# A change to a kernel

A Trainium2 kernel in Tile. Each change is traced through the code before it is run; then its result is given, and at the end why.

## The inputs

From the reference program:

~~~python
D_MODEL = 1024
BATCH = 1
SEQ = 512
DEPTH = 2
HEAD_DIM = 64
ATTN_SCALE = HEAD_DIM ** -0.5
ROPE_THETA = 10000.0
Q_BLOCK = 128
NEG_INF = -1e30
NORM_EPS = 1e-6
A_HEADS = D_MODEL // (4 * HEAD_DIM)
A_KV_HEADS = max(1, A_HEADS // 2)
A_WINDOW = 128
B_HEADS = D_MODEL // (4 * HEAD_DIM)
B_KV_HEADS = 1
CMP_STRIDE = 16
CMP_LEN = 2 * CMP_STRIDE
CMP_HIDDEN = 4 * HEAD_DIM
SLC_LEN = 64
SLC_TOPK = 16
NSA_WINDOW = 512
SLC_FORCED_SCORE = 1e9
C_HEAD_DIM = 128
C_HEADS = D_MODEL // (2 * C_HEAD_DIM)
CONV_WIDTH = 4
GDN_CHUNK = 64
D_FF_RAW = -(-8 * D_MODEL // 3)
D_FF = -(-D_FF_RAW // 256) * 256
A_Q = A_HEADS * HEAD_DIM
A_KV = A_KV_HEADS * HEAD_DIM
B_Q = B_HEADS * HEAD_DIM
B_KV = B_KV_HEADS * HEAD_DIM
B_GATES = 3 * B_HEADS
C_QK = C_HEADS * C_HEAD_DIM
MIX_WIDTH = A_Q + B_Q + C_QK
IN_SPLITS = (A_Q, A_KV, A_KV, B_Q, B_KV, B_KV, B_KV, B_KV, B_KV, B_KV, B_GATES, 3 * C_QK, C_QK, C_HEADS, C_HEADS)
IN_WIDTH = sum(IN_SPLITS)
_drawn_inputs = setup_inputs
def setup_inputs(seed: int = 0) -> dict:
    key = jax.random.key(seed)
    ks = jax.random.split(key, 24)
    f32 = jnp.float32
    L, D = DEPTH, D_MODEL
    cmp_in = CMP_LEN * HEAD_DIM
    def nrm(k, shape, scale):
        return jax.random.normal(k, shape, f32) * scale
    dt = jnp.exp(jax.random.uniform(ks[16], (L, C_HEADS), f32, math.log(1e-3), math.log(1e-1)))
    return {
        'x': nrm(ks[0], (BATCH, SEQ, D), 1.0),
        'c': nrm(ks[1], (BATCH, D), 1.0),
        'norm_mix': 1.0 + nrm(ks[2], (L, D), 0.1),
        'norm_ffn': 1.0 + nrm(ks[3], (L, D), 0.1),
        'ada_w': nrm(ks[4], (L, D, 6 * D), 0.5 * D ** -0.5),
        'ada_b': nrm(ks[5], (L, 6 * D), 0.01),
        'w_in': nrm(ks[6], (L, D, IN_WIDTH), D ** -0.5),
        'attn_sinks': nrm(ks[7], (L, A_HEADS), 1.0),
        'cmp_k_w1': nrm(ks[8], (L, cmp_in, CMP_HIDDEN), cmp_in ** -0.5),
        'cmp_k_w2': nrm(ks[9], (L, CMP_HIDDEN, HEAD_DIM), CMP_HIDDEN ** -0.5),
        'cmp_v_w1': nrm(ks[10], (L, cmp_in, CMP_HIDDEN), cmp_in ** -0.5),
        'cmp_v_w2': nrm(ks[11], (L, CMP_HIDDEN, HEAD_DIM), CMP_HIDDEN ** -0.5),
        'cmp_pe_k': nrm(ks[12], (L, CMP_LEN, HEAD_DIM), 0.1),
        'cmp_pe_v': nrm(ks[13], (L, CMP_LEN, HEAD_DIM), 0.1),
        'gdn_conv_w': nrm(ks[14], (L, CONV_WIDTH, 3 * C_QK), CONV_WIDTH ** -0.5),
        'gdn_A_log': jnp.log(jax.random.uniform(ks[15], (L, C_HEADS), f32, 1.0, 16.0)),
        'gdn_dt_bias': dt + jnp.log(-jnp.expm1(-dt)),
        'gdn_norm': 1.0 + nrm(ks[17], (L, C_HEAD_DIM), 0.1),
        'w_out': nrm(ks[18], (L, MIX_WIDTH, D), MIX_WIDTH ** -0.5),
        'w_gate_up': nrm(ks[19], (L, D, 2 * D_FF), D ** -0.5),
        'w_down': nrm(ks[20], (L, D_FF, D), D_FF ** -0.5),
        'final_norm': 1.0 + nrm(ks[21], (D,), 0.1),
    }
def setup_inputs(seed=0):
    import zlib
    import numpy as np
    out = dict(_drawn_inputs(seed))
    spreads = {}
    factors = {'ada_b': 3.952,
     'attn_sinks': 33.305,
     'cmp_k_w1': 5.295,
     'cmp_k_w2': 5.023,
     'cmp_pe_k': 8.0,
     'cmp_pe_v': 8.0,
     'gdn_A_log': 3.808,
     'gdn_norm': 3.222}
    for name, (base, spread) in spreads.items():
        noise = np.random.default_rng([zlib.crc32(name.encode()), seed]).standard_normal(out[name].shape)
        drawn = base * np.exp(spread * noise) if base else spread * noise
        out[name] = jnp.asarray(drawn.astype(out[name].dtype))
    for name, factor in factors.items():
        out[name] = (out[name] * factor).astype(out[name].dtype)
    return out
~~~

## The kernel

This version passes the check below. Parts that the changes do not touch are left out, as marked.

~~~python
from contextlib import ExitStack
import numpy as np
import concourse.bass as bass
import concourse.tile as tile
from concourse import mybir
F32 = mybir.dt.float32
F32R = mybir.dt.float32r
AF = mybir.ActivationFunctionType
OP = mybir.AluOpType
AX = mybir.AxisListType
PSUM = bass.MemoryType.PSUM
D = 1024
S = 512
DEPTH = 2
NK = 8
NB = 4
NH = 4
HD = 64
CD = 128
D_FF = 2816
NF = D_FF // 128
NCMP = 31
CMPW = 32
EPS = 1e-6
NEG = -1e30
SCALE = HD ** -0.5
AQ, AK, AV, BQ, BKC, BKS, BVS, BKW, BVW, CQKV, CZ, CAB = (
    0, 256, 384, 512, 768, 896, 960, 1024, 1088, 1164, 2700, 3212)
_CONST = {}
def _consts():
# ... lines 31 to 62 left out
    at, cols = {}, 0
    for name, a in parts.items():
        at[name] = (cols, a.shape[1])
        cols += a.shape[1]
    return np.ascontiguousarray(np.concatenate(list(parts.values()), axis=1)), at
CONSTS, CONST_AT = _consts()
def trunk(ctx, tc, I, out, dbg=None):
    nc = tc.nc
    V, A, G, T = nc.vector, nc.scalar, nc.gpsimd, nc.tensor
    dbg = dbg or {}
    cp = ctx.enter_context(tc.tile_pool(name="cp", bufs=1))
    xp = ctx.enter_context(tc.tile_pool(name="xp", bufs=1))
    b8 = ctx.enter_context(tc.tile_pool(name="b8", bufs=8))
    wr = ctx.enter_context(tc.tile_pool(name="wr", bufs=2))
    wp = ctx.enter_context(tc.tile_pool(name="wp", bufs=2))
    c8 = ctx.enter_context(tc.tile_pool(name="c8", bufs=1))
    ab = ctx.enter_context(tc.tile_pool(name="ab", bufs=3))
    s2 = ctx.enter_context(tc.tile_pool(name="s2", bufs=16))
    sm = ctx.enter_context(tc.tile_pool(name="sm", bufs=1))
    ps = ctx.enter_context(tc.tile_pool(name="ps", bufs=3, space=PSUM))
    BANKS = dict(mm=2, gd=2, tp=2, po=2)
    def P(tag, name):
        return ps.tile([128, 512], F32, tag=tag, name=name, bufs=BANKS[tag])
    SLOTS = dict(u=6, acc=1, g=4, vn=1, ot=1, st=1, pt=2)
    SLOT_OF = dict(acc="acc", ssq="st", vn="vn", ot="ot", st="st", ptt="pt", ee="pt")
    for n in ("gsq", "dt", "td", "pq", "p64", "osq", "kd"):
        SLOT_OF[n] = "g"
    def S2(name, dt=F32):
        tag = SLOT_OF.get(name, "u")
        return s2.tile([128, 512], dt, tag=tag, name=name, bufs=SLOTS[tag])
    def B8(tag, name, shape=(128, 4, 512), dt=F32):
        n = int(np.prod(shape[1:]))
        t = b8.tile([128, 2048], dt, tag=tag, name=name, bufs=4 if tag == "h" else 1)
        t = t[:, :n]
        if len(shape) == 3:
            t = t.rearrange("p (a b) -> p a b", a=shape[1])
        return t
    def small(name, n, bufs=2):
        return sm.tile([128, n], F32, tag=name, name=name, bufs=bufs)
    def mm(o, l, r, start=True, stop=True):
        return T.matmul(o, l, r, start=start, stop=stop)
    def view4(t):
        return t.rearrange("p (a b) -> p a b", a=4)
    cst = cp.tile([128, CONST_AT["eye16"][0]], F32, name="cst")
    def const(name):
        a, n = CONST_AT[name]
        return cst[:, a:a + n]
    ident, ones = const("ident"), const("ones")
    nv = 113 + 8
    vrow = [S2(f"vrow{l}") for l in range(DEPTH)]
    vcol = [cp.tile([128, nv], F32, name=f"vcol{l}") for l in range(DEPTH)]
    mods = [cp.tile([128, 48], F32, name=f"mods{l}") for l in range(DEPTH)]
    na = [cp.tile([128, 8], F32, name=f"na{i}") for i in range(2 * DEPTH)]
    hsc = cp.tile([128, DEPTH, 12], F32, name="hsc")
    mhalf = cp.tile([128, 32], F32, name="mhalf")
    onesd = cp.tile([128, 2], F32, name="onesd")
    scol = cp.tile([128, 8], F32, name="scol")
    cst_ = [cp.tile([128, 128], F32, name=f"cs{j}") for j in range(2)]
    xws = [cp.tile([128, 8, 32], F32, name=f"xw{j}") for j in range(2)]
    kc = cp.tile([128, 64], F32, name="kc")
    vcb = cp.tile([128, 2, 128], F32, name="vcb")
    for t in cst_ + xws + [kc, vcb]:
        G.memset(t, 0.0)
    def rows(ap, n):
        return ap.rearrange("(r c) -> r c", c=128)[:n]
    nc.sync.dma_start(cst[:, 0:128], I["consts"][:, 0:128])
    nc.sync.dma_start(vrow[0][113:121, :128], rows(I["c"][0], 8))
    def load_vrows(l):
        v = vrow[l]
        nc.sync.dma_start(v[0:8, :128], rows(I["norm_mix"][l], 8))
        nc.sync.dma_start(v[8:16, :128], rows(I["norm_ffn"][l], 8))
        nc.sync.dma_start(v[16:64, :128], rows(I["ada_b"][l], 48))
        nc.sync.dma_start(v[64:112, :128], I["gdn_conv_w"][l].rearrange("w (r c) -> (w r) c", c=128))
        nc.sync.dma_start(v[112:113, :128], rows(I["gdn_norm"][l], 1))
    load_vrows(0)
    xin = [B8(f"q{2 + j}", f"xin{j}", (128, 2, 1024)) for j in range(2)]
    for j in range(2):
        nc.sync.dma_start(xin[j], I["x"][0, 256 * j:256 * j + 256].rearrange("(b p) c -> p b c", p=128))
    V.memset(mhalf, -0.5)
    V.memset(onesd, 1.0 / D)
    def turn_vrows(l, n):
        p = P("tp", "pv")
        T.transpose(p[:, :n], vrow[l][0:n, :128], ident[0:n, 0:n])
        V.tensor_copy(vcol[l][:, :n], p[:, :n])
    turn_vrows(0, 121)
    A.activation(scol, vcol[0][:, 113:121], AF.Silu)
    def ada_raw():
        return wr.tile([128, 4, 512], F32, tag="wraw", name="araw")
    def ada(l, m, halves=(0, 1), tile_=ada_raw, on_pe=False, eng=G):
        for half in halves:
            c0 = m * D + half * 512
            c = m * 8 + half * 4
            if not on_pe:
                acc = S2("acc")
            for piece in range(2):
                raw = tile_()
                nc.sync.dma_start(raw, I["ada_w"][l, piece * 512:piece * 512 + 512, c0:c0 + 512]
                                  .rearrange("(k p) c -> p k c", p=128))
                for kk in range(4):
                    k = piece * 4 + kk
                    if on_pe:
                        if k == 0:
                            p = P("tp", "pada")
                        for j in range(4):
                            mm(p[:, j:j + 1], raw[:, kk, j * 128:j * 128 + 128], scol[:, k:k + 1],
                               start=(k == 0 and j == 0), stop=(k == 7 and j == 3))
                    elif eng is V:
                        if k == 0:
                            V.tensor_scalar(acc, raw[:, kk], scol[:, 0:1], None, op0=OP.mult)
                        else:
                            V.scalar_tensor_tensor(acc, raw[:, kk], scol[:, k:k + 1], acc, op0=OP.mult, op1=OP.add)
                    else:
                        o = acc if k == 0 else raw[:, kk]
                        A.activation(o, raw[:, kk], AF.Copy, scale=scol[:, k:k + 1])
                        if k:
                            G.tensor_tensor(acc, acc, o, op=OP.add)
                yield
            if on_pe:
                V.tensor_add(mods[l][:, c:c + 4], p[:, 0:4], vcol[l][:, 16 + c:20 + c])
            else:
                p = P("tp", "pada")
                for j in range(4):
                    T.transpose(p[:, j * 128:j * 128 + 128], acc[:, j * 128:j * 128 + 128], ident)
                V.tensor_reduce(mods[l][:, c:c + 4], view4(p), axis=AX.X, op=OP.add)
                V.tensor_add(mods[l][:, c:c + 4], mods[l][:, c:c + 4], vcol[l][:, 16 + c:20 + c])
            if m in (1, 4):
                i = 2 * l + (m == 4)
                g = (0 if m == 1 else 8) + half * 4
                V.scalar_tensor_tensor(na[i][:, half * 4:half * 4 + 4], mods[l][:, c:c + 4], 1.0, vcol[l][:, g:g + 4],
                                       op0=OP.add, op1=OP.mult)
    def run(g):
        for _ in g:
            pass
    HALF = (slice(0, 256), slice(256, 512))
    class Norm:
        def __init__(self):
            self.ssq = S2("ssq")
        def add(self, k, sl=slice(0, 512), eng=V):
            if k == 0:
                A.activation(self.ssq[:, sl], xt[k][:, sl], AF.Square)
                return
            sq = S2("sq")
            A.activation(sq[:, sl], xt[k][:, sl], AF.Square)
            eng.tensor_tensor(self.ssq[:, sl], self.ssq[:, sl], sq[:, sl], op=OP.add)
        def finish(self, na_, b_):
            hh, hl = [], []
            for j in range(2):
                hh.append(B8("h", f"hh{j}", dt=F32R))
                hl.append(B8("h", f"hl{j}", dt=F32R))
            for i, sl in enumerate(HALF):
                p = P("tp", "pstat")
                for b in range(2):
                    mm(p[:, b:b + 1], self.ssq[:, i * 256 + b * 128:i * 256 + b * 128 + 128], onesd[:, 0:1])
                ms = small("ms", 2)
                V.tensor_scalar(ms, p[:, 0:2], EPS, None, op0=OP.add)
                rs = small("rs", 2)
                G.tensor_tensor(rs, ms, mhalf[:, 0:2], op=OP.pow)
                pb = P("po", "pbc")[:, 0:256]
                for b in range(2):
                    mm(pb[:, b * 128:b * 128 + 128], rs[:, b:b + 1].to_broadcast([128, 128]), ident)
                for k in range(NK):
                    t = S2("ht")[:, 0:256]
                    o = hh[k // 4][:, k % 4, sl]
                    bk = b_[:, k:k + 1]
                    V.scalar_tensor_tensor(t, xt[k][:, sl], na_[:, k:k + 1], pb, op0=OP.mult, op1=OP.mult)
                    A.activation(o, t, AF.Identity, bias=bk)
                    V.scalar_tensor_tensor(hl[k // 4][:, k % 4, sl], t, bk, o.bitcast(F32), op0=OP.add, op1=OP.subtract)
            return ([hh[k // 4][:, k % 4] for k in range(NK)], [hl[k // 4][:, k % 4] for k in range(NK)])
    xt = [xp.tile([128, 512], F32, name=f"x{k}") for k in range(NK)]
    for k in range(NK):
        p = P("mm", "px")
        for b in range(NB):
            T.transpose(p[:, b * 128:b * 128 + 128], xin[b // 2][:, b % 2, k * 128:k * 128 + 128], ident)
        A.activation(xt[k], p, AF.Copy)
    first = iter([("h", 0), ("h", 1), ("h", 2), ("h", 3), ("q0", 0), ("q1", 0)])
    def first_raw():
        f = next(first, None)
        return ada_raw() if f is None else B8(f[0], "araw")
    for half in range(2):
        for m in (1, 0):
            run(ada(0, m, (half,), first_raw, m == 0, V))
    norm = Norm()
    for k in range(NK):
        norm.add(k, eng=G)
    def raw_piece(w, r0, nk, c0, n):
        raw = wr.tile([128, 2048], F32, tag="wraw", name="wraw")
        v = raw[:, :nk * n].rearrange("p (k c) -> p k c", k=nk)
        nc.sync.dma_start(v, w[r0:r0 + 128 * nk, c0:c0 + n].rearrange("(k p) c -> p k c", p=128))
        return v
    def split(src, to=None):
        nk, n = src.shape[1], src.shape[2]
        if to is not None:
            hi, lo = to[:, 0], to[:, 1]
        else:
            hi, lo = (wp.tile([128, 1024], F32R, tag=t, name=t)[:, :nk * n].rearrange("p (k c) -> p k c", k=nk)
                      for t in ("whi", "wlo"))
        A.activation(hi, src, AF.Copy)
        V.tensor_tensor(lo, src, hi.bitcast(F32), op=OP.subtract)
        return hi, lo
    def product(p, w, r, c0=0, sl=slice(0, 512)):
        (wh, wl), (rh, rl) = w, r
        n = len(rh)
        for k in range(n):
            a, b = wh[:, k, c0:c0 + 128], wl[:, k, c0:c0 + 128]
            mm(p[:, sl], a, rh[k][:, sl], start=(k == 0), stop=False)
            mm(p[:, sl], a, rl[k][:, sl], start=False, stop=False)
            mm(p[:, sl], b, rh[k][:, sl], start=False, stop=(k == n - 1))
    def update(m, p, g, norm_, sl=slice(0, 512)):
        V.scalar_tensor_tensor(xt[m][:, sl], p[:, sl], g, xt[m][:, sl], op0=OP.mult, op1=OP.add)
        if norm_ is not None:
            norm_.add(m, sl)
    def late():
        nc.sync.dma_start(cst[:, 128:], I["consts"][:, 128:CONST_AT["eye16"][0]])
        for l in range(DEPTH):
            for n, name in enumerate(("attn_sinks", "gdn_A_log", "gdn_dt_bias")):
                src = I[name]
                nc.sync.dma_start(hsc[:, l, 4 * n:4 * n + 4], bass.AP(
                    tensor=src.tensor, offset=src.offset + 4 * l, ap=[[0, 128], [1, 4]]))
        load_vrows(1)
        turn_vrows(1, 113)
    def layer(l, side, norm):
        w_in = I["w_in"][l]
        vc, md = vcol[l], mods[l]
        def feed(n=1):
            for _ in range(n):
                next(side, None)
        h = norm.finish(na[2 * l], md[:, 0:8])
        wt = [[], []]
        tl = [(B8("q0", "wth", (128, 7, 276), F32R), B8("q1", "wtl", (128, 7, 276), F32R)),
              (S2("wth7", F32R)[:, :276].unsqueeze(1), S2("wtl7", F32R)[:, :276].unsqueeze(1))]
        for k0, nk, hl_, o0 in ((0, 4, 0, 0), (4, 3, 0, 4), (7, 1, 1, 0)):
            raw = wr.tile([128, 2048], F32, tag="wraw", name="rawt")[:, :nk * 276].rearrange("p (k c) -> p k c", k=nk)
            for c0, n, o in ((AV, 128, 0), (BVS, 64, 128), (BVW, 76, 192), (CAB, 8, 268)):
                nc.sync.dma_start(raw[:, :, o:o + n], w_in[128 * k0:128 * (k0 + nk), c0:c0 + n]
                                  .rearrange("(k p) c -> p k c", p=128))
            hi, lo = (t[:, o0:o0 + nk] for t in tl[hl_])
            A.activation(hi, raw, AF.Copy)
            V.tensor_tensor(lo, raw, hi.bitcast(F32), op=OP.subtract)
            for k in range(nk):
                wt[0].append(hi[:, k])
                wt[1].append(lo[:, k])
        if l == 0:
            late()
        vtok = c8.tile([128, NB, 256], F32, tag="vtok", name="vtok")
        gt = small("gt", 80, 1).rearrange("p (b c) -> p b c", b=4)
        for b in range(NB):
            p = P("mm", "pvt")[:, 0:276]
            bs = slice(b * 128, b * 128 + 128)
            for k in range(NK):
                mm(p, h[0][k][:, bs], wt[0][k], start=(k == 0), stop=False)
                mm(p, h[0][k][:, bs], wt[1][k], start=False, stop=False)
                mm(p, h[1][k][:, bs], wt[0][k], start=False, stop=(k == NK - 1))
            A.activation(vtok[:, b], p[:, 0:256], AF.Copy)
            V.tensor_copy(gt[:, b], p[:, 256:276])
        sg = small("sg", 80, 1).rearrange("p (b c) -> p b c", b=4)
# ... lines 318 to 323 left out
        V.scalar_tensor_tensor(e, xa, -1.0, xa, op0=OP.mult, op1=OP.max)
        A.activation(e, e, AF.Exp, scale=-1.0)
        z = small("spz", 16, 1)
        V.tensor_scalar(z, e, 2.0, None, op0=OP.add)
# ... lines 328 to 335 left out
        V.scalar_tensor_tensor(q, q, 1.0, z, op0=OP.add, op1=OP.mult)
        V.tensor_scalar(xa, xa, 0.0, None, op0=OP.max)
        V.scalar_tensor_tensor(xa, q, 2.0, xa, op0=OP.mult, op1=OP.add)
# ... lines 339 to 351 left out
        ckv = {n: c8.tile([128, NH, S], F32, tag=n, name=n) for n in ("ck", "cq", "cv", "cz")}
        def conv(p, n, hd):
            ti = {"cq": 0, "ck": 4, "cv": 8}[n] + hd
            cw = [vc[:, 64 + 12 * w + ti:65 + 12 * w + ti] for w in range(4)]
            acc = S2("cacc")
            A.activation(acc, p, AF.Identity, scale=cw[3])
            for s in (1, 2, 3):
                V.scalar_tensor_tensor(acc[:, s:], p[:, :S - s], cw[3 - s], acc[:, s:], op0=OP.mult, op1=OP.add)
            if n != "cv":
                A.activation(ckv[n][:, hd], acc, AF.Silu)
                return
            A.activation(acc, acc, AF.Silu)
            p = P("gd", "pt")
            for c in range(NB):
                T.transpose(p[:, c * 128:c * 128 + 128], acc[:, c * 128:c * 128 + 128], ident)
            V.tensor_tensor(ckv[n][:, :, hd * 128:hd * 128 + 128], view4(p),
                            beta[:, :, hd:hd + 1].to_broadcast([128, 4, 128]), op=OP.mult)
        def pair(c0, then):
            raw = raw_piece(w_in, 0, NK, c0, 256)
            for j in range(2):
                w = split(raw[:, :, j * 128:j * 128 + 128])
                p = P("mm", "pj")
                product(p, w, h)
                then(p, j)
        def convs(n, off):
            for j in range(2):
                pair(CQKV + off + 256 * j, lambda p, i: conv(p, n, 2 * j + i))
                feed()
# ... lines 380 to 383 left out
        def turn(src, c):
            p = P("gd", "pt")
            for hd in range(NH):
                T.transpose(p[:, hd * 128:hd * 128 + 128], src[:, hd, c * 128:c * 128 + 128], ident)
            return p
        def sumsq(p, dst, junk):
            A.activation(junk, p, AF.Square)
            V.tensor_reduce(dst, view4(junk), axis=AX.X, op=OP.add)
        for c in range(NB):
            p = turn(ck, c)
            j = S2("gsq")
            sumsq(p, ss[:, 4 * c:4 * c + 4], j)
            p = turn(cq, c)
            j = S2("gsq")
            sumsq(p, ss[:, 16 + 4 * c:20 + 4 * c], j)
        rr = small("rr", 32, 1)
        V.tensor_scalar(ss, ss, EPS, None, op0=OP.add)
# ... lines 401 to 412 left out
        at = B8("q1", "at", (128, 16, 128))
        qk = B8("q2", "qk", (128, 16, 128))
        for c in range(NB):
            cs = slice(c * 128, c * 128 + 128)
            p = P("tp", "pgr")
            for hd in range(NH):
                i = 4 * c + hd
                mm(p[:, hd * 128:hd * 128 + 128], gg[:, i:i + 1].to_broadcast([128, 128]), const("anc"))
            dt_ = S2("dt")
            V.tensor_tensor(view4(dt_), view4(p), const("mband")[:, 0:128].unsqueeze(1).to_broadcast([128, 4, 128]), op=OP.add)
            for hd in range(NH):
# ... lines 424 to 427 left out
            for hd in range(NH):
                i = 4 * c + hd
                mm(p[:, hd * 128:hd * 128 + 128], bneg[:, i:i + 1].to_broadcast([128, 128]), ident)
            ee = S2("ee")
            V.tensor_tensor(ee, p, dt_, op=OP.mult)
            G.tensor_tensor(view4(dt_), view4(dt_), ident.unsqueeze(1).to_broadcast([128, 4, 128]), op=OP.add)
# ... lines 434 to 451 left out
        for r in range(4):
            s = slice(32 * r, 32 * r + 32)
            V.transpose(al[s], at[s, :, s].rearrange("p m i -> p i m").unsqueeze(2).to_broadcast([32, 32, 2, 16]))
        nc.sync.dma_start(lane[:, 1024:1536], I["consts"][:, CONST_AT["eye16"][0]:])
        for j in range(31):
            n = 31 - j
            G.tensor_tensor(pr[:, :n], al[:, j + 1:, j:j + 1].to_broadcast([128, n, 16]),
                            xl[:, j:j + 1].to_broadcast([128, n, 16]), op=OP.mult)
            G.tensor_tensor(xl[:, j + 1:], xl[:, j + 1:], pr[:, :n], op=OP.add)
        td = S2("td").rearrange("p (a b) -> p a b", a=16)
        for r in range(4):
            s = slice(32 * r, 32 * r + 32)
# ... lines 464 to 467 left out
        for a in range(16):
            for b in (0, 64):
                mm(p16[b + 32:b + 64, a], at[b:b + 32, a, b + 32:b + 64], td[b:b + 32, a])
        pq = S2("pq")
        pq16 = pq.rearrange("p (a b) -> p a b", a=16)
        A.activation(pq[32:64], p[32:64], AF.Copy)
        V.tensor_copy(pq[96:128], p[96:128])
        p = P("gd", "pi2")
        p16 = p.rearrange("p (a b) -> p a b", a=16)
        for a in range(16):
            mm(p16[0:32, a], pq16[32:64, a], up[32:64, a, 32:64])
            mm(p16[32:64, a], up[32:64, a, 32:64], pq16[32:64, a])
            mm(p16[64:96, a], pq16[96:128, a], up[96:128, a, 96:128])
        A.activation(up[0:32, :, 32:64], p16[0:32], AF.Copy)
        A.activation(up[64:96, :, 96:128], p16[64:96], AF.Copy)
        t64 = lane.rearrange("p (a b) -> p a b", a=16)[0:64, :, 0:64]
        V.tensor_copy(t64[0:32, :, 0:32], td[0:32])
# ... lines 485 to 488 left out
        for j in range(2):
            p = P("gd", "pi3").rearrange("p (a b) -> p a b", a=8)
            for a in range(8):
                mm(p[64:128, a], at[0:64, 8 * j + a, 64:128], t64[:, 8 * j + a])
            p64[j] = S2("p64").rearrange("p (a b) -> p a b", a=8)
            A.activation(p64[j][64:128], p[64:128], AF.Copy)
        for j in range(2):
            p = P("gd", "pi4").rearrange("p (a b) -> p a b", a=8)
# ... lines 497 to 501 left out
        for c in range(NB):
# ... lines 503 to 505 left out
            if c < NB - 1:
                p = turn(ck, c)
                kd = S2("kd")
                V.tensor_tensor(view4(kd), view4(p), kdc[:, 4 * c:4 * c + 4].unsqueeze(2).to_broadcast([128, 4, 128]),
                                op=OP.mult)
# ... lines 511 to 519 left out
            for hd in range(NH):
                mm(p[:, hs[hd]], up[:, 4 * c + hd], r_[:, hs[hd]])
            vn = S2("vn")
            A.activation(vn, p, AF.Copy)
            ot = S2("ot")
            if c:
                p = P("gd", "pqs")
                for hd in range(NH):
                    mm(p[:, hs[hd]], cq[:, hd, cs], st[:, hs[hd]])
                for hd in range(NH):
                    i = 4 * c + hd
                    A.activation(ot[:, hs[hd]], p[:, hs[hd]], AF.Identity, scale=qsc[:, i:i + 1])
            if c < NB - 1:
                p = P("gd", "psu")
                for hd in range(NH):
                    mm(p[:, hs[hd]], kd[:, hs[hd]], vn[:, hs[hd]])
                if c == 0:
                    st = S2("st")
                    V.tensor_copy(st, p)
                else:
                    for hd in range(NH):
                        i = 4 * c + hd
# ... lines 542 to 546 left out
            for hd in range(NH):
                i = 4 * c + hd
                if c:
                    V.scalar_tensor_tensor(ot[:, hs[hd]], p[:, hs[hd]], rqs[:, i:i + 1], ot[:, hs[hd]],
                                           op0=OP.mult, op1=OP.add)
                else:
                    A.activation(ot[:, hs[hd]], p[:, hs[hd]], AF.Identity, scale=rqs[:, i:i + 1])
            j = S2("osq")
            so = small("so", 4)
            sumsq(ot, so, j)
# ... lines 557 to 563 left out
            V.scalar_tensor_tensor(view4(j), view4(p), vc[:, 112:113], cz[:, :, cs], op0=OP.mult, op1=OP.mult)
            A.activation(och[:, :, cs], view4(j), AF.Copy)
            V.tensor_tensor(ocl[:, :, cs], view4(j), och[:, :, cs].bitcast(F32), op=OP.subtract)
        def rope(p, dst):
            w = S2("sw")
            for r in range(4):
                A.activation(w[32 * r:32 * r + 32], p[32 * (r ^ 1):32 * (r ^ 1) + 32], AF.Copy)
            V.tensor_tensor(dst, p, const("cos"), op=OP.mult)
            G.tensor_tensor(w, w, const("sin"), op=OP.mult)
            V.tensor_add(dst, dst, w)
        def stack_q(src, half, dst):
            a, b = (slice(0, 64), slice(64, 128)) if half == 0 else (slice(64, 128), slice(0, 64))
            A.activation(dst[a], src[a], AF.Copy)
            V.tensor_tensor(dst[b], src[a], dst[a].bitcast(F32), op=OP.subtract)
        def stack_k(src, half, hi, lo):
            a = slice(64 * half, 64 * half + 64)
            for b in (slice(0, 64), slice(64, 128)):
                A.activation(hi[b], src[a], AF.Copy)
            for b in (slice(0, 64), slice(64, 128)):
                V.tensor_tensor(lo[b], src[a], hi[a].bitcast(F32), op=OP.subtract)
        aq, bq, bqr = (ab.tile([128, 2, 512], F32, tag="ab", name=n) for n in ("aq", "bq", "bqr"))
        kk = [c8.tile([128, 512], F32, tag=n, name=n) for n in ("kcv", "ksw")]
        kk.insert(0, None)
        akd = ab.tile([128, 2, 512], F32, tag="ab4", name="akd", bufs=1)
        def single(view, then):
            w = split(view)
            p = P("mm", "pj")
            product(p, w, h)
            then(p)
        raw = raw_piece(w_in, 0, NK, BKC, 256)
        single(raw[:, :, 0:128], lambda p: A.activation(kk[1], p, AF.Copy))
        raw2 = wr.tile([128, 2048], F32, tag="wraw", name="wraw")[:, :1024].rearrange("p (k c) -> p k c", k=8)
        V.tensor_copy(raw2[:, :, 0:64], raw[:, :, 128:192])
        nc.sync.dma_start(raw2[:, :, 64:128], w_in[:, BKW:BKW + 64].rearrange("(k p) c -> p k c", p=128))
        single(raw2, lambda p: rope(p, kk[2]))
        pe = small("pe", 128, 1)
        nc.sync.dma_start(pe[0:32, 0:64], I["cmp_pe_k"][l])
        nc.sync.dma_start(pe[0:32, 64:128], I["cmp_pe_v"][l])
        p = P("tp", "ppe")
        T.transpose(p[:, 0:32], pe[0:32], ident[0:32, 0:32])
        pet = small("pet", 32, 1)
        V.tensor_copy(pet, p[:, 0:32])
        w2 = c8.tile([128, 2, 3, 64], F32, tag="w2", name="w2")
        for j, n in ((0, "cmp_k_w2"), (1, "cmp_k_w2"), (2, "cmp_v_w2")):
            nc.sync.dma_start(w2[:, :, j], I[n][l].rearrange("(k p) c -> p k c", p=128))
        pc = [P("po", "pcmp") for _ in range(2)]
        kv = kk[1]
        for piece in range(4):
            raw = wr.tile([128, 8, 256], F32, tag="wraw", name="craw")
            for j, n in ((0, "cmp_k_w1"), (1, "cmp_v_w1")):
                nc.sync.dma_start(raw[64 * j:64 * j + 64], I[n][l, 512 * piece:512 * piece + 512]
                                  .rearrange("(a d) c -> d a c", d=64))
            xw = xws[piece % 2]
            win = bass.AP(tensor=kv.tensor, offset=kv.offset + 8 * piece, ap=[kv.ap[0], [1, 8], [16, NCMP]])
            V.tensor_tensor(xw[:, :, 0:NCMP], win,
                            pet[:, 8 * piece:8 * piece + 8].unsqueeze(2).to_broadcast([128, 8, NCMP]), op=OP.add)
            for j in range(2):
                for a in range(8):
                    g = 32 * (a % 4)
                    T.matmul(pc[j][g:g + 32, 0:256], xw[64 * j:64 * j + 64, a], raw[64 * j:64 * j + 64, a],
                             start=(piece == 0 and a < 4), stop=(piece == 3 and a >= 4), tile_position=(64 * j, g))
        hc = S2("hc").rearrange("p (a b) -> p a b", a=2)
        p = P("tp", "pct")
        for j in range(2):
            A.activation(hc[:, j], pc[j][:, 0:256], AF.Copy)
            for i in range(2):
                mm(p[:, 64 * i + 32 * j:64 * i + 32 * j + 32], hc[:, j, 128 * i:128 * i + 128], const("sel"))
# ... lines 631 to 644 left out
        def both(p, j):
            A.activation(bq[:, j], p, AF.Copy)
            rope(p, bqr[:, j])
        def rope_k(p):
            t = S2("kr")
            rope(p, t)
            for j in range(2):
                for b in range(2):
                    A.activation(akd[64 * b:64 * b + 64, j], t[64 * j:64 * j + 64], AF.Copy)
        pair(BQ, both)
        pair(AQ, lambda p, j: rope(p, aq[:, j]))
        single(raw_piece(w_in, 0, NK, AK, 128), rope_k)
        def weights_t(pts, nkb):
            p, t = P("tp", "ppt"), S2("ptt")
            res = []
            for pt in pts:
                o = len(res) * nkb
                for kb in range(nkb):
                    T.transpose(p[:, (o + kb) * 128:(o + kb) * 128 + 128], pt[:, kb * 128:kb * 128 + 128], ident)
                res.append(t[:, o * 128:(o + nkb) * 128])
            n = len(pts) * nkb * 128
            A.activation(t[:, :n], p[:, :n], AF.Copy)
            return res
        def attend(score, order, qb, k0, mask, wgt, sink=None):
            n = (qb + 1 - k0) * 128
# ... lines 670 to 672 left out
            for i, hd in enumerate(order):
                if i % pack == 0:
                    pb, tb = P("mm", "psc"), S2("sc")
                p, t = (x[:, i % pack * n:i % pack * n + n] for x in (pb, tb))
                score(p, hd, slice(qb * 128, qb * 128 + 128), slice(k0 * 128, k0 * 128 + n))
                V.tensor_tensor_reduce(t, p, mask[:, mask.shape[1] - n:], 1.0, -3e38, OP.add, OP.max, mx[:, hd:hd + 1])
                pts[hd] = t
            nm = small("nm", 4, 4)
            if sink is not None:
                V.scalar_tensor_tensor(mx, sink, 1.0 / SCALE, mx, op0=OP.mult, op1=OP.max)
            V.tensor_scalar(nm, mx, -SCALE, None, op0=OP.mult)
            for hd in range(NH):
                A.activation(pts[hd], pts[hd], AF.Exp, bias=nm[:, hd:hd + 1], scale=SCALE,
                             accum_out=lsum[:, hd:hd + 1])
            if sink is not None:
                es = small("es", 4, 4)
                V.tensor_add(es, sink, nm)
                A.activation(es, es, AF.Exp)
                V.tensor_add(lsum, lsum, es)
            V.reciprocal(lsum, lsum)
            if wgt is not None:
                V.tensor_mul(lsum, lsum, wgt)
            for hd in range(NH):
                (V, G)[hd % 2].tensor_scalar(pts[hd], pts[hd], lsum[:, hd:hd + 1], None, op0=OP.mult)
            return pts
        def emit_o(po, j0, qb):
            v = po[:, 0:256].rearrange("p (a b) -> p a b", a=2)
            o = (slice(None), slice(j0, j0 + 2), slice(qb * 128, qb * 128 + 128))
            A.activation(abh[o], v, AF.Copy)
            V.tensor_tensor(abl[o], v, abh[o].bitcast(F32), op=OP.subtract)
        def mix_values(po, pts, nkb, val, start, stop):
            for j2 in range(2):
                two = pts[2 * j2:2 * j2 + 2]
                pt = weights_t(two, nkb) if nkb <= 2 else weights_t(two[:1], nkb) + weights_t(two[1:], nkb)
                for j in range(nkb):
                    for i in range(2):
                        mm(po[64 * i:64 * i + 64, 128 * j2:128 * j2 + 128], val(j, 2 * j2 + i),
                           pt[i][:, j * 128:j * 128 + 128],
                           start=(start and j2 == 0 and j == 0), stop=(stop and j2 == 1 and j == nkb - 1))
        bqs, bks, abh, abl = (B8("h", n, dt=F32R) for n in ("bqs", "bks", "abh", "abl"))
        sink = hsc[:, l, 0:4]
        def score_a(p, hd, qs, ks):
            b = slice(64 * (hd % 2), 64 * (hd % 2) + 64)
            mm(p, aq[b, hd // 2, qs], akd[b, hd // 2, ks])
# ... lines 717 to 725 left out
        for j in range(2):
            stack_k(kk[2], j, bks[:, 2 * j], bks[:, 2 * j + 1])
        cm = const("cmask").rearrange("p (b n) -> p b n", b=NB)
        cvd = const("cvalid").rearrange("p (b n) -> p b n", b=NB)
        for qb in range(NB):
# ... lines 731 to 742 left out
            for hd in range(NH):
                A.activation(t4[:, hd], t4[:, hd], AF.Exp, bias=nm[:, hd:hd + 1], scale=SCALE)
            V.tensor_tensor(t4, t4, cvd[:, qb].unsqueeze(1).to_broadcast([128, 4, NCMP]), op=OP.mult)
            V.tensor_reduce(lsum, t4, axis=AX.X, op=OP.add)
# ... lines 747 to 755 left out
                def score_b(p, hd, qs, ks):
                    mm(p, bqs[:, hd, qs], bks[:, 2 * br, ks], stop=False)
                    mm(p, bqs[:, hd, qs], bks[:, 2 * br + 1, ks], start=False)
                pts = attend(score_b, (0, 1, 2, 3), qb, 0, const("mfull"), sg[:, qb, 4 + 4 * br:8 + 4 * br])
                mix_values(po, pts, qb + 1, lambda j, hd: vtok[:, j, 128 + 64 * br:192 + 64 * br], False, br == 1)
            emit_o(po, 2, qb)
            feed()
        oh = [abh[:, j] for j in range(4)] + [och[:, j] for j in range(4)]
        ol = [abl[:, j] for j in range(4)] + [ocl[:, j] for j in range(4)]
        norm = Norm()
        for piece in range(4):
            raw = raw_piece(I["w_out"][l], 0, NK, 256 * piece, 256)
            if piece == 3:
                w = [split(raw[:, :, j * 128:j * 128 + 128]) for j in range(2)]
                for sl in HALF:
                    for j in range(2):
                        p = P(("mm", "gd")[j], "pw")
                        product(p, w[j], (oh, ol), 0, sl)
                        update(6 + j, p, md[:, 22 + j:23 + j], norm, sl)
                break
            for j in range(2):
                m = 2 * piece + j
                p = P(("mm", "gd")[j], "pw")
                product(p, split(raw[:, :, j * 128:j * 128 + 128]), (oh, ol))
                update(m, p, md[:, 16 + m:17 + m], norm)
        return norm
    def ffn(l, side, norm):
        md = mods[l]
        h = norm.finish(na[2 * l + 1], md[:, 24:32])
        wg, wd = I["w_gate_up"][l], I["w_down"][l]
        for g in range(6):
            f0, nt = max(4 * g - 2, 0), 4 if g else 2
            hh, hl = (B8(f"q{g % 2 * 2 + j}", n, dt=F32R) for j, n in ((0, "fh"), (1, "fl")))
            for t0 in range(0, nt, 2):
                rg = raw_piece(wg, 0, NK, (f0 + t0) * 128, 256)
                ru = raw_piece(wg, 0, NK, D_FF + (f0 + t0) * 128, 256)
                for j in range(2):
                    t = t0 + j
                    wgs, wus = split(rg[:, :, j * 128:j * 128 + 128]), split(ru[:, :, j * 128:j * 128 + 128])
                    for sl in HALF if f0 + t == 0 else (slice(0, 512),):
                        pg, pu = P("mm", "pg"), P("gd", "pu")
                        product(pg, wgs, h, 0, sl)
                        product(pu, wus, h, 0, sl)
                        s = S2("sil")[:, sl]
                        A.activation(s, pg[:, sl], AF.Silu)
                        V.tensor_tensor(s, s, pu[:, sl], op=OP.mult)
                        A.activation(hh[:, t, sl], s, AF.Copy)
                        V.tensor_tensor(hl[:, t, sl], s, hh[:, t, sl].bitcast(F32), op=OP.subtract)
                next(side, None)
            r = ([hh[:, t] for t in range(nt)], [hl[:, t] for t in range(nt)])
            if f0 + nt < NF:
                for c0 in range(0, D, 512):
                    raw = raw_piece(wd, f0 * 128, nt, c0, 512)
                    for c1 in range(0, 512, 256):
                        w = split(raw[:, :, c1:c1 + 256])
                        for c2 in (0, 128):
                            m = (c0 + c1 + c2) // 128
                            p = P("tp" if c2 else "po", "pd")
                            product(p, w, r, c2)
                            update(m, p, md[:, 40 + m:41 + m], None)
                    next(side, None)
                continue
            norm = Norm()
            w = []
            for c0 in range(0, D, 512):
                raw = raw_piece(wd, f0 * 128, nt, c0, 512)
                for c1 in range(0, 512, 256):
                    t = c8.tile([128, 2, 4, 256], F32R, tag=("ck", "cq", "cv", "cz")[len(w)], name="wres")
                    w.append(split(raw[:, :, c1:c1 + 256], t))
            for sl in HALF:
                for m in range(NK):
                    p = P(("po", "tp", "mm", "gd")[m % 4], "pd")
                    product(p, w[m // 2], r, m % 2 * 128, sl)
                    update(m, p, md[:, 40 + m:41 + m], norm, sl)
        return norm
    def chain(*gens):
        for g in gens:
            yield from g
    for l in range(DEPTH):
        side = chain(*[ada(l, m) for m in ((2, 4, 3, 5) if l == 0 else (5,))])
        norm = layer(l, side, norm)
        run(side)
        side = chain(*[ada(1, m) for m in (1, 0, 2, 3, 4)]) if l == 0 else iter(())
        norm = ffn(l, side, norm)
        run(side)
    fn = ab.tile([128, 1024], F32, tag="ab", name="fn")
    src = I["final_norm"]
    nc.sync.dma_start(fn, bass.AP(tensor=src.tensor, offset=src.offset, ap=[[0, 128], [1, 1024]]))
    for b in range(NB):
        p2 = [P("mm", "pf"), P("gd", "pf")]
        for k in range(NK):
            T.transpose(p2[k // 4][:, 128 * (k % 4):128 * (k % 4) + 128], xt[k][:, b * 128:b * 128 + 128], ident)
        s = small("fs", 2)
        j = S2("fsq")
        for n in range(2):
            A.activation(j, p2[n], AF.Square, accum_out=s[:, n:n + 1])
        r = small("fr", 1)
        V.tensor_add(r, s[:, 0:1], s[:, 1:2])
        V.tensor_scalar(r, r, 1.0 / D, EPS, op0=OP.mult, op1=OP.add)
        G.tensor_tensor(r, r, mhalf[:, 0:1], op=OP.pow)
        o = ab.tile([128, 1024], F32, tag="ab", name="of")
        for n in range(2):
            V.scalar_tensor_tensor(o[:, 512 * n:512 * n + 512], p2[n], r[:, 0:1], fn[:, 512 * n:512 * n + 512],
                                   op0=OP.mult, op1=OP.mult)
        nc.sync.dma_start(out[0, b * 128:b * 128 + 128], o)
_INS = ["x", "c", "norm_mix", "norm_ffn", "ada_w", "ada_b", "w_in", "attn_sinks", "cmp_k_w1", "cmp_k_w2", "cmp_v_w1",
        "cmp_v_w2", "cmp_pe_k", "cmp_pe_v", "gdn_conv_w", "gdn_A_log", "gdn_dt_bias", "gdn_norm", "w_out",
        "w_gate_up", "w_down", "final_norm"]
def kernel(**inputs):
    import concourse.bacc as bacc
    from concourse.bass_utils import run_bass_kernel_spmd
    nc = bacc.Bacc("TRN2", target_bir_lowering=False, num_devices=1, dynamic_dma_scratch_size=1024)
    arrays, aps = {}, {}
    for name in _INS:
        a = np.ascontiguousarray(inputs[name])
        arrays[f"in_{name}_dram"] = a
        aps[name] = nc.dram_tensor(f"in_{name}_dram", a.shape, mybir.dt.from_np(a.dtype), kind="ExternalInput").ap()
    arrays["consts_dram"] = CONSTS
    aps["consts"] = nc.dram_tensor("consts_dram", CONSTS.shape, F32, kind="ExternalInput").ap()
    out = nc.dram_tensor("out_0_dram", (1, S, D), F32, kind="ExternalOutput").ap()
    with tile.TileContext(nc, schedule_with_timeline_sim=True) as tc, ExitStack() as ctx:
        trunk(ctx, tc, aps, out)
    r = run_bass_kernel_spmd(nc, [arrays], core_ids=[0])
    return r.results[0]["out_0_dram"]
~~~

## The check

Each version is built for the chip and then run in the instruction-level simulator with its race detector on. The run must end, and the outputs must be finite and agree with the reference within bounds. A version can fail by a data race, a semaphore race, a deadlock, NaN or inf, wrong values, a read of memory that it has not written, or a refusal by the build. The simulator fills memory that was never written with NaN and refuses most reads of bytes that still belong to an earlier tile. Tile gives a tile its slot at its first write; tiles of one tag take their slots in the order in which the code first writes them, while other ready work may be reordered; a deadlock over slots is found when the kernel is built.

## Change 1, to the kernel above

~~~diff
--- before.py
+++ after.py
@@ -148,34 +148,45 @@
     A.activation(scol, vcol[0][:, 113:121], AF.Silu)
     def ada_raw():
         return wr.tile([128, 4, 512], F32, tag="wraw", name="araw")
+    def ada_raw2():
+        return ab.tile([128, 2, 512], F32, tag="ab", name="araw2")
     def ada(l, m, halves=(0, 1), tile_=ada_raw, on_pe=False, eng=G):
         for half in halves:
             c0 = m * D + half * 512
             c = m * 8 + half * 4
-            if not on_pe:
-                acc = S2("acc")
-            for piece in range(2):
+            k = 0
+            acc = None
+            while k < NK:
                 raw = tile_()
-                nc.sync.dma_start(raw, I["ada_w"][l, piece * 512:piece * 512 + 512, c0:c0 + 512]
+                nk = raw.shape[1]
+                nc.sync.dma_start(raw, I["ada_w"][l, k * 128:(k + nk) * 128, c0:c0 + 512]
                                   .rearrange("(k p) c -> p k c", p=128))
-                for kk in range(4):
-                    k = piece * 4 + kk
+                for kk in range(nk):
                     if on_pe:
                         if k == 0:
                             p = P("tp", "pada")
                         for j in range(4):
                             mm(p[:, j:j + 1], raw[:, kk, j * 128:j * 128 + 128], scol[:, k:k + 1],
                                start=(k == 0 and j == 0), stop=(k == 7 and j == 3))
-                    elif eng is V:
-                        if k == 0:
-                            V.tensor_scalar(acc, raw[:, kk], scol[:, 0:1], None, op0=OP.mult)
+                    else:
+                        t = raw[:, kk]
+                        if tile_ is not ada_raw2:
+                            if k == 0:
+                                acc = S2("acc")
+                            o = acc
                         else:
-                            V.scalar_tensor_tensor(acc, raw[:, kk], scol[:, k:k + 1], acc, op0=OP.mult, op1=OP.add)
-                    else:
-                        o = acc if k == 0 else raw[:, kk]
-                        A.activation(o, raw[:, kk], AF.Copy, scale=scol[:, k:k + 1])
-                        if k:
-                            G.tensor_tensor(acc, acc, o, op=OP.add)
+                            o = t
+                        if eng is V and k:
+                            V.scalar_tensor_tensor(o, t, scol[:, k:k + 1], acc, op0=OP.mult, op1=OP.add)
+                        elif eng is V:
+                            V.tensor_scalar(o, t, scol[:, 0:1], None, op0=OP.mult)
+                        elif k:
+                            A.activation(t, t, AF.Copy, scale=scol[:, k:k + 1])
+                            G.tensor_tensor(o, t, acc, op=OP.add)
+                        else:
+                            A.activation(o, t, AF.Copy, scale=scol[:, 0:1])
+                        acc = o
+                    k += 1
                 yield
             if on_pe:
                 V.tensor_add(mods[l][:, c:c + 4], p[:, 0:4], vcol[l][:, 16 + c:20 + c])
@@ -801,7 +812,7 @@
                         V.tensor_tensor(s, s, pu[:, sl], op=OP.mult)
                         A.activation(hh[:, t, sl], s, AF.Copy)
                         V.tensor_tensor(hl[:, t, sl], s, hh[:, t, sl].bitcast(F32), op=OP.subtract)
-                next(side, None)
+                    next(side, None)
             r = ([hh[:, t] for t in range(nt)], [hl[:, t] for t in range(nt)])
             if f0 + nt < NF:
                 for c0 in range(0, D, 512):
@@ -835,7 +846,7 @@
         side = chain(*[ada(l, m) for m in ((2, 4, 3, 5) if l == 0 else (5,))])
         norm = layer(l, side, norm)
         run(side)
-        side = chain(*[ada(1, m) for m in (1, 0, 2, 3, 4)]) if l == 0 else iter(())
+        side = chain(*[ada(1, m, tile_=ada_raw2) for m in (1, 0, 2, 3, 4)]) if l == 0 else iter(())
         norm = ffn(l, side, norm)
         run(side)
     fn = ab.tile([128, 1024], F32, tag="ab", name="fn")
~~~

### Trace

**Step 1. The diff, hunk by hunk.**
- `ada_raw2` is new: an F32 `[128, 2, 512]` tile, pool `ab`, tag `"ab"`, three slots.
- In `ada`, `while k < NK` replaces `for piece in range(2)`, and `nk = raw.shape[1]` sets the DMA row range.
- The accumulate branch now picks `o`: the `S2("acc")` tile for the old tile sources, or the raw slice `t` for `ada_raw2`. `acc = o` follows each k.
- In `ffn`, `next(side, None)` moves into the inner `for j in range(2)` loop.
- The side work of layer 0's ffn passes `tile_=ada_raw2`.

**Step 2. Indices with four-block tiles.** `ada_raw` is `[128, 4, 512]`, and `first_raw` returns either it or a `B8` view of default shape `(128, 4, 512)`. So nk = 4. First trip: k = 0, rows `0:512`, kk 0..3, k ends at 4. Second trip: rows 512:1024, k ends at 8 and the loop stops. The row slice is formed before `k += 1` runs, so it uses the starting k. There are 2 halves × 2 m × 2 pieces = 8 calls of `first_raw`, the same as before; six come from the list and two from `wraw`.

**Step 3. Indices with two-block tiles.** nk = 2: rows 0:256, 256:512, 512:768, 768:1024. The rearrange `"(k p) c -> p k c"` gives [128, 2, 512], equal to the tile. `scol[:, k:k + 1]` moves 0..7 with the blocks. All eight blocks are covered once.

**Step 4. The matmul branch.** Does moving the increment disturb the accumulation flags? `k == 0` allocates `p` once; `start` is true only at k = 0, j = 0, and `stop` only at k = 7, j = 3. The Trainium skill's PSUM page says the first flagged matmul clears the bank's bits, and that later unflagged ones overwrite where a bit is clear and add where it is set. Columns 1..3 at k = 0 find clear bits and overwrite; k = 1..7 add. `k += 1` sits after the if/else, so this branch advances too. `acc` stays None here, but only `p` is read by the tail under `if on_pe`.

**Step 5. The V branch and the old G branch.** With `tile_` equal to `first_raw` or `ada_raw`, k = 0 makes `acc = S2("acc")` and `o = acc`. V writes `acc` by `tensor_scalar`, then for k = 1..7 `scalar_tensor_tensor(acc, t, scol, acc)`. The G path scales `t` in place on A and adds `G.tensor_tensor(acc, t, acc)`. The operands of a commutative add are swapped, nothing more. The `S2` call is later, but a slot is given at first write, and that write is unchanged.

**Step 6. The new chained sum by hand.** Call the four tiles R0..R3.
- k = 0: A writes R0[0] scaled in place; `acc` = R0[0].
- k = 1: A scales R0[1]; G writes R0[1] = R0[1] + R0[0]; `acc` = R0[1].
- k = 2: the DMA fills R1; A scales R1[0]; G writes R1[0] + R0[1] into R1[0].
- k = 7: G writes R3[1] = R3[1] + R3[0], the sum of eight.

`o` is assigned on every pass, so `acc` is never None where it is read. The output equals input 0 exactly, with no shifted overlap, and input 1 is disjoint. Every operand is SBUF F32, so GpSimd touches no PSUM.

**Step 7. Is R(i) still valid when R(i+1) reads it?** The add at k = 2 is an accessor of R0, so R0's release follows it. Two tiles are live at once, against `bufs=3`. R3 of one half is also read by the four transposes. These are emitted after the `yield`, on the next resumption, before the next half calls `tile_()`. Which other code could claim tag `"ab"` in the gap? In `ffn` none: the pools there are `wraw`, `whi`/`wlo`, `b8`, `c8` and `s2`. At most the pending tile plus two new ones are held.

**Step 8. Other owners of tag `"ab"`.** `aq`, `bq`, `bqr` fill all three slots in layer 0. Their printed readers are rotations, `score_a` and query stacking inside `layer`, and they precede the first `ada_raw2` tile in code. `run(side)` exhausts the generator before `layer(1, ...)`, whose side is `ada(1, m)` for m = 5 with default `ada_raw`. Then come layer 1's own `aq`, `bq`, `bqr`, and after them `fn` and `of`. Thus no R tile waits for an owner whose release needs a later R tile. Part of `attend` and nearby lines are left out; they belong to layer code, which is unchanged.

**Step 9. Could the sync queue and slots form a cycle?** An R DMA needs a free slot of the tag, so with all three held it waits for an earlier tile's release. That release needs A scalings and G adds of earlier code. Weight DMAs behind it feed later matmuls only; A's earlier scalings do not need them. Every edge points backward in code, including the last half's transposes through `"tp"`. No cycle appears.

**Step 10. The moved resume.** g = 0 runs `t0` once and g = 1..5 twice, with two `j` each, giving 22 resumes; the down loops of g = 0..4 give 10. That is 32. The generator has 5 × 2 × 4 = 40 yields, so `run(side)` does the rest. At the new place `pg` and `pu` have had their readers emitted, but `rg`, `ru` are finished for that `t0` only at j = 1. The generator takes only `"tp"`, written and read inside one resumption. PSUM bank safety between T and V is by tracked dependencies.

**Step 11. Are the results ready for their readers?** ffn(0) reads `mods[0]` columns 24..47, finished by the layer's `run(side)`. layer(1) starts with `na[2]` and `mods[1][:, 0:8]`; all of m = 1, 0, 2, 3, 4 are emitted before it. m = 4 writes `na[3]` from `vcol[1]`, filled by `turn_vrows(1, 113)` in `late()`. Nothing reads before its writer.

**Step 12. Space and names.** An R tile is 2 × 512 × 4 = 4096 bytes per partition, equal to `aq`, so the tag does not grow. The `acc` slot stays. `raw.shape` is new on a direct tile, while `.offset`, `.ap` and `.tensor` are already read from the direct tile `kv`, and `split` reads `.shape` from views; no printed line speaks against it.

**Step 13. Weighing.** No fault was found. The riskiest new access is the read of `acc` inside the previous rotating tile, including across the `yield`. `G.tensor_tensor(o, t, acc, op=OP.add)` and the transposes make themselves accessors of that tile, with three slots for two live tiles and no foreign claimant in `ffn`. The forecast is that the version passes.

Verdict before the run: it passes the check (chance of passing: 93 in 100).

### Result

The version passed the check.

## Why change 1 passed

A near version deadlocked:

~~~text
DeadlockException: Deadlock detected!
Tile w2_8058 (needed by I-8059, InstDMACopy from kernel.py::612) is waiting for a slot of tag 'w2' (without tag= or offset=, a tile's tag is its name) of pool 'c8' (bufs=1); all of that tag's slots are held by w2_2039.
Tile wraw_1992 (needed by I-1994, InstDMACopy from kernel.py::601) is waiting for a slot of tag 'wraw' (without tag= or offset=, a tile's tag is its name) of pool 'wr' (bufs=2); all of that tag's slots are held by araw_1498, wraw_1960.
If the tiles on a line above must be live at the same time, raise bufs= for their tag or give some of them another tag.
[cut]
~~~

From that version to this one:

~~~diff
--- before.py
+++ after.py
@@ -169,15 +169,22 @@
                             mm(p[:, j:j + 1], raw[:, kk, j * 128:j * 128 + 128], scol[:, k:k + 1],
                                start=(k == 0 and j == 0), stop=(k == 7 and j == 3))
-                    elif eng is V:
-                        if acc is None:
-                            V.tensor_scalar(raw[:, kk], raw[:, kk], scol[:, 0:1], None, op0=OP.mult)
+                    else:
+                        t = raw[:, kk]
+                        if tile_ is not ada_raw2:
+                            if k == 0:
+                                acc = S2("acc")
+                            o = acc
                         else:
-                            V.scalar_tensor_tensor(raw[:, kk], raw[:, kk], scol[:, k:k + 1], acc, op0=OP.mult, op1=OP.add)
-                        acc = raw[:, kk]
-                    else:
-                        A.activation(raw[:, kk], raw[:, kk], AF.Copy, scale=scol[:, k:k + 1])
-                        if acc is not None:
-                            G.tensor_tensor(raw[:, kk], raw[:, kk], acc, op=OP.add)
-                        acc = raw[:, kk]
+                            o = t
+                        if eng is V and k:
+                            V.scalar_tensor_tensor(o, t, scol[:, k:k + 1], acc, op0=OP.mult, op1=OP.add)
+                        elif eng is V:
+                            V.tensor_scalar(o, t, scol[:, 0:1], None, op0=OP.mult)
+                        elif k:
+                            A.activation(t, t, AF.Copy, scale=scol[:, k:k + 1])
+                            G.tensor_tensor(o, t, acc, op=OP.add)
+                        else:
+                            A.activation(o, t, AF.Copy, scale=scol[:, 0:1])
+                        acc = o
                     k += 1
                 yield
~~~

The easiest break is a half-finished adaLN sum holding a shared weight slot across `yield`. In the near version the sum always lived in `raw[:, kk]`, even with the default `ada_raw`. Its last tile is read by the `pada` transposes, which are written only after the next resumption.

The message shows `araw_1498` and `wraw_1960` holding both `wraw` slots while `wraw_1992` waits. The likely cycle: `V.tensor_copy(raw2[:, :, 0:64], raw[:, :, 128:192])` needs a slot for `raw2` and keeps `raw` alive. The other slot needs the later `pada` transposes. `pada` is behind `pct` in tag `tp`, and `pct` needs the `craw` tiles, which are behind `raw2` in tag `wraw`. The `w2` line, a second `w2` tile behind `w2_2039`, is likely a consequence.

Here `if tile_ is not ada_raw2:` with `acc = S2("acc")` and `o = acc` ends all reads of a `wraw` tile before the `yield`. The pending sum sits in tag `acc`, whose only user is `ada`. Chaining in raw tiles remains only for `ada_raw2`, in `ffn`, where no other code claims tag `ab` and three slots serve two live tiles. The deciding rule, first writes of one tag in code order, comes from the stated check; the held slots come from the message.

On a chip. No chip run of this version is shown, and a pass in the simulator leaves that open.

The trace in hindsight. Steps 7 and 8 decided it: they looked for other claimants of the chained tiles' tag across the `yield` and found none in `ffn`. Step 5 kept the separate `acc` for default tiles but did not state that this frees `wraw` before the `yield`.

Step 9 is false in "feed later matmuls only": `split` reads the weights first, by `A.activation(hi, src, AF.Copy)` and a Vector subtract.

Step 11 is false in "reads `mods[0]` columns 24..47": `ffn` reads 24..31 and 40..47; m = 4 reaches it through `na[1]`.

Step 7's list of pools in `ffn` is incomplete: `Norm.finish` there also takes tiles from `sm` and `ps`. Neither carries tag `ab`, so its conclusion stands.

The other counts hold: 8 `first_raw` calls, 32 resumes, 40 yields, 4096 bytes. The pass settles the doubts of step 9 on slot order and step 12 on `raw.shape`. Step 8 rested partly on left-out layer lines.

To carry over. When a generator's running sum is moved into a rotating input tile, check which reads of that tile come after a `yield`, and whether the code run in between claims slots of the same tag.
